# A change to a kernel

A Trainium2 kernel in raw Bass. Each change is traced through the code before it is run; then its result is given, and at the end why.

## The inputs

From the reference program:

~~~python
D_MODEL = 2048
BATCH = 1
SEQ = 512
DEPTH = 1
D_MIX = D_MODEL
HEAD_DIM = 64
RWKV_WIDTH = D_MIX // 2
FOX_WIDTH = D_MIX - RWKV_WIDTH
RWKV_HEADS = RWKV_WIDTH // HEAD_DIM
FOX_HEADS = FOX_WIDTH // HEAD_DIM
DECAY_LORA = max(32, int(round(1.8 * D_MODEL ** 0.5 / 32)) * 32)
ICLR_LORA = max(32, int(round(1.8 * D_MODEL ** 0.5 / 32)) * 32)
GATE_LORA = max(32, int(round(0.6 * D_MODEL ** 0.8 / 32)) * 32)
RWKV_COLS = 3 * RWKV_WIDTH + DECAY_LORA + ICLR_LORA + GATE_LORA
FOX_COLS = 3 * FOX_WIDTH + FOX_HEADS
N_IN = RWKV_COLS + FOX_COLS
D_FF = -(-(8 * D_MODEL) // (3 * 256)) * 256
PLE_DIM = 256
BLOCK_Q = 128
RMS_EPS = 1e-6
GN_EPS = 64e-5
kernel_name = "rwkv7_fox_hybrid_layer"
~~~

The reference program's inputs, by name, type and shape:

~~~text
x: float32 [1, 512, 2048]
p: float32 [1, 1, 512, 256]
attn_norm_g: float32 [1, 2048]
w_in: float32 [1, 2048, 6608]
shift_mu: float32 [1, 3520]
w0: float32 [1, 1024]
w2: float32 [1, 96, 1024]
a0: float32 [1, 1024]
a2: float32 [1, 96, 1024]
g2: float32 [1, 256, 1024]
k_k: float32 [1, 1024]
k_a: float32 [1, 1024]
r_k: float32 [1, 16, 64]
lnx_g: float32 [1, 1024]
lnx_b: float32 [1, 1024]
q_norm_g: float32 [1, 64]
k_norm_g: float32 [1, 64]
fgate_b: float32 [1, 16]
w_out: float32 [1, 2048, 2048]
ffn_norm_g: float32 [1, 2048]
w_gate: float32 [1, 2048, 5632]
w_up: float32 [1, 2048, 5632]
w_down: float32 [1, 5632, 2048]
ple_proj: float32 [1, 256, 2048]
ple_norm_g: float32 [1, 2048]
ple_gate_norm_g: float32 [1, 2048]
ple_gate_w: float32 [1, 2048, 2048]
ple_gate_b: float32 [1, 2048]
~~~

## The kernel

This version passes the check below. Parts that the changes do not touch are left out, as marked.

~~~python
import math
import concourse.bass as bass
from concourse import mybir
F32 = mybir.dt.float32
F32R = mybir.dt.float32r
BF16 = mybir.dt.bfloat16
U32 = mybir.dt.uint32
ALU = mybir.AluOpType
ACT = mybir.ActivationFunctionType
AX = mybir.AxisListType
P = 128
SEQ = 512
D_MODEL = 2048
KT = D_MODEL // P
HALF = KT // 2
# ... lines 16 to 20 left out
LORA_SLABS = 4
GROUP_SLABS = 12
# ... lines 23 to 31 left out
LATE_SLABS = LATE * OUT_SLABS // KT
# ... lines 33 to 37 left out
N_PROJ = N_FFN + CHUNKS * CHUNK_SLABS
PROJ_SLABS = 2
# ... lines 40 to 46 stand in the diff
NC = SEQ // CH
ROUND_AT, SUBTRACT_AT = ((0, 8), (0, 3)), ((0, 8), (2, 4))
ITEMS_START, ITEM_STEPS = 5, 5
TAIL_TILES = [*range(6), *range(8, 14), 6, 7, 14, 15]
# ... lines 51 to 65 stand in the diff
    PAR[_name] = (sum(w for _, w in PAR.values()), _width)
N_PAR = sum(w for _, w in PAR.values())
MU_K, MU_R, MU_V, K_K, K_A, R_K, W0, A0, LN_G, LN_B = range(10)
NG_PAR = 10
def after(eng, sem, value):
    if not (isinstance(value, int) and value <= 0):
        eng.wait_ge(sem, value)
def layer(nc, d):
    sems = {}
    def S(name):
        if name not in sems:
            sems[name] = nc.alloc_semaphore(name)
        return sems[name]
    scratch = {}
    def own_wait(eng, place=1):
# ... lines 81 to 83 left out
        elif eng.engine == mybir.EngineType.Pool:
            nc.gpsimd.tensor_tensor(t[:, place:place + 1], t[:, 0:1], t[:, 0:1], ALU.add)
        else:
            nc.scalar.activation(t[:, 1:2], t[:, 0:1], ACT.Copy)
    f32 = lambda name, shape: nc.dram_tensor(name, shape, F32)
    y_dram = f32("y_scratch", [KT, P, SEQ]).ap()
    c_dram = f32("c_scratch", [2, 16, SEQ]).ap()
# ... lines 91 to 99 stand in the diff
    raw = sb("raw", [P, 2, HALF * P])
    w_hi = sb("w_hi", [P, 4, HALF * P], F32R)
    w_lo = sb("w_lo", [P, 4, HALF * P], F32R)
# ... lines 103 to 112 left out
    at[0] = first
# ... lines 114 to 122 left out
    at[0] = first
# ... lines 124 to 128 left out
    at[0] = shared
# ... lines 130 to 135 left out
    rstd_h = sb("rstd_h", [P, SEQ])
    at[0] = shared
# ... lines 138 to 141 left out
    u_t = sb("u_t", [P, SEQ + 1])
    t1 = sb("t1", [P, SEQ])
    t2 = sb("t2", [P, SEQ])
# ... lines 145 to 156 left out
    at[0] = last_keys
    cf = sb("cf", [P, 2, SEQ])
    at[0] = overlay
    acc_x = sb("acc_x", [P, 2, SEQ])
    at[0] = overlay
# ... lines 162 to 166 left out
    at[0] = after_keys
# ... lines 168 to 171 left out
    at[0] = after_keys + 4 * 4 * NC * CH
# ... lines 173 to 175 left out
    at[0] = after_keys + 4 * 2 * NC * CH
# ... lines 177 to 181 left out
    at[0] = after_keys
    x_raw = sb("x_raw", [P, KT, SEQ])
    sqx = sb("sqx", [P, 4, SEQ])
    after_start = at[0]
    at[0] = after_probs
# ... lines 187 to 189 left out
    bonus = sb("bonus", [P, 2, SEQ])
# ... lines 191 to 197 left out
    g_par = sb("g_par", [P, 2, NG_PAR])
    st_scale = sb("st_scale", [P, 2, NC])
# ... lines 200 to 205 stand in the diff
        a, w = PAR[name]
        return par[:, a:a + w]
    def const(c, n=P):
        return consts[:, c:c + n]
# ... lines 210 to 214 left out
    raw_landed = [S("raw_landed_first_half"), S("raw_landed_second_half")]
    hi_ready, lo_ready, weights_used = S("hi_ready"), S("lo_ready"), S("weights_used")
    tile_evacuated = S("tile_evacuated")
    ring_slots = lambda n_par, half: 2 * n_par + half
    def load_slab(sp, n, src, cols=(HALF * P, HALF * P), start=0):
        for half in range(2):
            after(sp, lo_ready, 2 * n + half - 1)
            sp.dma_start(raw[:, half, 0:cols[half]], src[:, start + sum(cols[:half]):start + sum(cols[:half + 1])]
                         ).then_inc(raw_landed[half], 16)
    def round_slab(act, n, par2, cols=(HALF * P, HALF * P), halves=(0, 1)):
        for half in halves:
            act.wait_ge(raw_landed[half], 16 * (n + 1))
            after(act, weights_used, 2 * n + half - 3)
            nc.scalar.activation(w_hi[:, ring_slots(par2, half), 0:cols[half]], raw[:, half, 0:cols[half]],
                                 ACT.Copy).then_inc(hi_ready, 1)
    def subtract_slab(dve, n, par2, cols=(HALF * P, HALF * P), halves=(0, 1)):
        for half in halves:
            dve.wait_ge(hi_ready, 2 * n + half + 1)
            s = ring_slots(par2, half)
            nc.vector.tensor_tensor(w_lo[:, s, 0:cols[half]], raw[:, half, 0:cols[half]],
                                    w_hi[:, s, 0:cols[half]].bitcast(F32), ALU.subtract).then_inc(lo_ready, 1)
# ... lines 236 to 242 left out
    def multiply_slab(pe, n, par2, x_hi, x_lo, kts=(HALF, HALF), side=None, bank=None, input_ready=None, used=None):
# ... lines 244 to 246 left out
        kt = 0
        for half in range(2):
# ... lines 249 to 266 left out
    def both_heads(out, weights, moving, start, stop, done=None, cross=False):
        for h in range(2):
            ins = nc.tensor.matmul(out[hp(h + cross)], weights[hp(h)], moving[hp(h)], start=start, stop=stop,
# ... lines 270 to 275 stand in the diff
        if kind == 0 and kt == 8:
            if ft == 0:
# ... lines 278 to 280 left out
                if not (isinstance(g, int) and g == 0):
# ... lines 282 to 286 left out
            nc.tensor.matmul(aux[:], w2a2[0:LORA, 0, tok(ft)], tanh_w[0:LORA, :], start=True, stop=True
                             ).then_inc(S("z_done"), 1)
        if kind == 0 and kt == 10:
            pe.wait_ge(S("sigmoid_z_ready"), f + 1)
            nc.tensor.matmul(aux[:], w2a2[0:LORA, 1, tok(ft)], xa_t[0:LORA, :], start=True, stop=True
                             ).then_inc(S("a_done"), 1)
        if kind == 1 and kt == 5:
# ... lines 294 to 303 stand in the diff
        pe.wait_ge(S("v_mixed"), f + 1)
        pe.wait_ge(S("bonus_ready"), f + 1)
        yield
        for c in range(NC):
            both_heads(aux[:, chunk(c)], t2[:, chunk(c)], ident, True, True, S("v_turned") if c == NC - 1 else None)
    def pe_fox_values(pe, g, ft):
        pe.wait_ge(tile_evacuated, LORA_SLABS + GROUP_SLABS * g + GROUP_SLABS - 1 + ft)
        for tt in range(TT):
# ... lines 312 to 331 stand in the diff
    def pe_finish(pe, s, kt, gp):
        if s != 0:
            return
        if kt in (1, 2):
            ft = kt - 1
            pe.wait_ge(S("Y_ready"), NC * gp + NC)
            nc.tensor.matmul(mean_bank[ft][:], const(C_BLK), AR[:, ft, 1, :], start=True, stop=True
# ... lines 339 to 342 left out
        if kt in (4, 5):
# ... lines 344 to 347 left out
        if kt in (7, 9):
# ... lines 349 to 540 left out
    def act_rwkv_prep(act, s, kt, g):
        ft, kind = s // 3, s % 3
        f = 2 * g + ft
        gp_col = lambda c: g_par[:, ft, c:c + 1]
        if kind == 0 and kt == 8:
            act.wait_ge(S("z_done"), f + 1)
            act.wait_ge(S("g_par_landed"), 16 * (g + 1))
            nc.scalar.activation(sg_t[:], aux[:], ACT.Sigmoid, bias=gp_col(W0)).then_inc(S("sigmoid_z_ready"), 1)
        if kind == 0 and kt == 10:
            act.wait_ge(S("a_done"), f + 1)
            nc.scalar.activation(a_t[:], aux[:], ACT.Sigmoid, bias=gp_col(A0)).then_inc(S("a_ready"), 1)
# ... lines 552 to 561 left out
        if kind == 1 and kt == 1:
            act.wait_ge(S("k_mixed"), f + 1)
            nc.scalar.activation(t1[:], t2[:], ACT.Square, scale=gp_col(K_K)).then_inc(S("k_square_ready"), 1)
        if kind == 1 and kt == 6:
            act.wait_ge(S("k_sum_ready"), f + 1)
# ... lines 567 to 576 stand in the diff
    def act_values(act, g, ft):
        act.wait_ge(S("v_turned"), 2 * (2 * g + ft + 1))
        nc.scalar.activation(v_st[:, :, ft, :], aux[:].rearrange("p (t c) -> p t c", t=NC), ACT.Copy
                             ).then_inc(S("v_st_ready"), 1)
    def act_fox_values(act, gf, ft):
        act.wait_ge(S("fox_v_turned"), gf + 1)
# ... lines 583 to 598 stand in the diff
            act_fox_values(act, 2 * g, 0)
    def act_finish(act, s, kt, gp):
# ... lines 601 to 604 left out
        if kt in (2, 3):
# ... lines 606 to 638 left out
    def act_recurrence(act, s, kt, g):
        st = slot_of(s, kt)
        c, k = chain_step(st)
        if st in X_SLOTS:
            m = X_SLOTS.index(st)
            for half in range(2):
                act.wait_ge(S("X_done"), 2 * (4 * g + 2 * m + half + 1))
                nc.scalar.activation(X_t[:, half * NC:(half + 1) * NC, :], by_chunk(level_bank[half][:]), ACT.Copy
                                     ).then_inc(S("X_ready"), 1)
        if k == 0:
            act.wait_ge(S("R0_done"), 2 * (NC * g + c + 1))
            if c == 0:
                act.wait_ge(S("B_turned"), 2 * ((NC - 1) * g + 1))
            nc.scalar.activation(R0_t[:], by_chunk(b3[:, 0:2 * CH]), ACT.Copy).then_inc(S("R0_ready"), 1)
            if c == 0:
                act_turned_B(act, g, c)
                act_turned_K(act, g, c)
        if k == U_AT:
            act.wait_ge(S("U_done"), 2 * (NC * g + c + 1))
            nc.scalar.activation(U_t[:], by_chunk(b7[:, 0:2 * CH]), ACT.Copy).then_inc(S("U_ready"), 1)
            if c < NC - 2:
                act_turned_B(act, g, c + 1)
        if k == STATE_AT:
            act.wait_ge(S("Y_done"), 2 * (NC * g + c + 1))
            nc.scalar.activation(AR[:, :, 1, chunk(c)], by_chunk(y_bank[c % 2][:, 0:2 * CH]), ACT.Copy
                                 ).then_inc(S("Y_ready"), 1)
            if c < NC - 2:
                act_turned_K(act, g, c + 1)
    def act_turned_B(act, g, c):
        act.wait_ge(S("B_turned"), 2 * ((NC - 1) * g + c + 1))
        nc.scalar.activation(bk_tok[:, c % 2, 0], by_chunk(b3[:, 2 * CH:4 * CH]), ACT.Copy
                             ).then_inc(S("B_tok_ready"), 1)
    def act_turned_K(act, g, c):
        act.wait_ge(S("K_turned"), 2 * ((NC - 1) * g + c + 1))
        nc.scalar.activation(bk_tok[:, c % 2, 1], by_chunk(b7[:, 2 * CH:4 * CH]), ACT.Copy
                             ).then_inc(S("K_tok_ready"), 1)
# ... lines 675 to 686 stand in the diff
            dve.wait_ge(S("fox_v_turned"), 2 * g)
        evacuate(dve, n, psum[(s - 1) % 2]).then_inc(tile_evacuated, 1)
        if kind == 1:
# ... lines 690 to 697 stand in the diff
        if kind == 0:
            if ft == 1:
                dve.wait_ge(S("v_turned"), 2 * f)
            after(dve, S("bonus_v_ready"), f)
            nc.vector.scalar_tensor_tensor(out=t2[:], in0=t1[:], scalar=gp_col(MU_K), in1=u_t[:, 1:SEQ + 1],
                                           op0=ALU.mult, op1=ALU.add).then_inc(S("k_mixed"), 1)
        if kind == 1:
            if ft == 0 and not (isinstance(g, int) and g == 0):
                dve.wait_ge(S("y_rwkv_stored"), 32 * g)
            nc.vector.scalar_tensor_tensor(out=AR[:, ft, 1, :], in0=t1[:], scalar=gp_col(MU_R),
                                           in1=u_t[:, 1:SEQ + 1], op0=ALU.mult, op1=ALU.add
                                           ).then_inc(S("r_mixed"), 1)
            dve.wait_ge(S("r_mixed"), f + 1)
            nc.vector.scalar_tensor_tensor(out=t1[:], in0=AR[:, ft, 1, :], scalar=gp_col(R_K), in1=t2[:],
# ... lines 712 to 723 stand in the diff
        gp_col = lambda c: g_par[:, ft, c:c + 1]
        if kind == 0 and kt == 9:
            dve.wait_ge(S("sigmoid_z_ready"), f + 1)
            after(dve, S("R_ready"), f)
            for c in range(NC):
                ins = nc.vector.tensor_tensor_scan(d_t[:, chunk(c)], ones[:, 0:CH], sg_t[:, chunk(c)], 0.0, ALU.mult,
# ... lines 730 to 735 left out
            nc.vector.tensor_tensor(d3, d3, mid[:].unsqueeze(2).to_broadcast([P, NC, CH]), ALU.subtract
                                    ).then_inc(S("d_ready"), 1)
# ... lines 738 to 743 stand in the diff
        if kind == 1 and kt == 9:
            dve.wait_ge(S("k_rnorm_ready"), f + 1)
            dve.wait_ge(S("decays_ready"), f + 1)
            nc.vector.scalar_tensor_tensor(out=t1[:], in0=t2[:], scalar=gp_col(K_K), in1=t1[:],
                                           op0=ALU.mult, op1=ALU.mult).then_inc(S("key_step"), 1)
            dve.wait_ge(S("key_step"), 6 * f + 1)
            nc.vector.scalar_tensor_tensor(out=AR[:, ft, 0, :], in0=t1[:], scalar=-1.0, in1=sg_t[:],
                                           op0=ALU.mult, op1=ALU.mult).then_inc(S("key_step"), 1)
        if kind == 1 and kt == 10:
            dve.wait_ge(S("key_step"), 6 * f + 2)
            nc.vector.tensor_tensor(t1[:], t1[:], a_t[:], ALU.mult).then_inc(S("key_step"), 1)
            dve.wait_ge(S("key_step"), 6 * f + 3)
            nc.vector.tensor_tensor(B_t[:, ft, :], t1[:], pi_t[:], ALU.mult).then_inc(S("key_step"), 1)
# ... lines 757 to 762 left out
        if kind == 1 and kt == 12:
            dve.wait_ge(S("key_step"), 6 * f + 6)
            nc.vector.tensor_tensor(K_t[:, ft, :], t2[:], pi_t[:], ALU.mult).then_inc(S("K_ready"), 1)
    def dve_arrival_fox(dve, s, g):
        n = LORA_SLABS + GROUP_SLABS * g + s - 1
        c = s - 7
        if c >= 1:
            if c <= 4:
                dve.wait_ge(S("fox_qk_ready"), 4 * g + c)
# ... lines 772 to 780 stand in the diff
                ps = slice(HD * hh, HD * hh + HD)
                ins = nc.vector.scalar_tensor_tensor(out=dst[0:HD, 2 * (c % 2) + hh, :], in0=u_t[ps, 1:SEQ + 1],
                                                     scalar=gain[ps, :], in1=t2[ps, :], op0=ALU.mult, op1=ALU.mult)
# ... lines 784 to 787 left out
        if kt in (1, 2):
# ... lines 789 to 793 left out
        if kt in (7, 10):
# ... lines 795 to 804 left out
        if kt in (8, 11):
# ... lines 806 to 810 left out
    def dve_attention(dve, s, kt, gp):
# ... lines 812 to 822 left out
        if q is not None and q % (2 * TT) == 2 * TT - 1:
            j = q // TT
            dve.wait_ge(S("pv_done"), 4 * gp + j + 1)
# ... lines 826 to 832 stand in the diff
        st = slot_of(s, kt)
        if st == LN_SLOT:
            nc.vector.tensor_copy(ln_par[:], g_par[:, :, LN_G:LN_B + 1]).then_inc(S("ln_kept"), 1)
# ... lines 836 to 860 left out
        if last_step == SB - 2 + SB % 2:
            dve.wait_ge(S("solve_step"), 28 * g + 28)
            nc.vector.tensor_tensor(solved[:, 0], block_t[:], const(C_I16, SB * SB).rearrange("p (r c) -> p r c", c=SB),
                                    ALU.add).then_inc(S("blocks_solved"), 1)
# ... lines 865 to 893 left out
    def pool_rwkv_prep(pool, s, kt, g):
        if s % 3 == 0 and kt == 11:
            pool.wait_ge(S("d_ready"), 2 * g + s // 3 + 1)
            nc.gpsimd.tensor_tensor(sg_t[:], d_t[:], sg_t[:], ALU.subtract).then_inc(S("d_prev_ready"), 1)
    def pool_attention(pool, s, kt, gp):
        q = attention_item(s, kt, "scale")
        if q is not None:
# ... lines 901 to 903 left out
            nc.gpsimd.tensor_scalar(probs[:, q % 2, 0:n], probs[:, q % 2, 0:n], small[:, 12 + q % 2:13 + q % 2],
                                    1.0, ALU.mult, ALU.mult).then_inc(S("probs_normed"), 1)
# ... lines 906 to 915 left out
        half, p = divmod(c, NC // 2)
# ... lines 917 to 931 left out
    def dve_arrival_lora(dve, m):
# ... lines 933 to 938 left out
        evacuate(dve, m, lora_bank[m]).then_inc(tile_evacuated, 1)
        dve.wait_ge(S("shift_ready"), m + 1)
# ... lines 941 to 948 left out
        if m == 0:
# ... lines 950 to 954 left out
            nc.vector.scalar_tensor_tensor(out=cf[fs, 1, :], in0=cf[fs, 0, :], scalar=-1.0, in1=cf[fs, 0, :],
                                           op0=ALU.mult, op1=ALU.max).then_inc(S("forget_step"), 1)
            dve.wait_ge(S("forget_log_step"), 2)
            nc.vector.scalar_tensor_tensor(out=cf[fs, 1, :], in0=cf[fs, 0, :], scalar=0.0, in1=cf[fs, 1, :],
                                           op0=ALU.min, op1=ALU.subtract).then_inc(S("forget_step"), 1)
# ... lines 960 to 967 left out
            nc.vector.tensor_scalar(cf[fs, 1, :], cf[fs, 0, :], -1.0, None, ALU.mult).then_inc(S("c_ready"), 1)
    def act_arrival_lora(act, m):
        if m == 0:
            act.wait_ge(S("lora_mixed"), 1)
            nc.scalar.activation(tanh_w[0:LORA, :], t2[0:LORA, :], ACT.Tanh).then_inc(S("tanh_ready"), 1)
# ... lines 973 to 977 left out
        if m >= 2:
            act.wait_ge(S("lora_mixed"), m)
            nc.scalar.activation(sig_g[:, m - 2, :], t2[:], ACT.Sigmoid).then_inc(S("sig_g_ready"), 1)
    def pool_arrival_lora(pool, m):
        pool.wait_ge(tile_evacuated, m + 1)
        nc.gpsimd.tensor_tensor(t1[:], u_t[:, 0:SEQ], u_t[:, 1:SEQ + 1], ALU.subtract).then_inc(S("shift_ready"), 1)
    def hn_steps(gain):
# ... lines 985 to 996 left out
        def on_pool(pool, idx):
            pool.wait_ge(S("h_squared"), idx + 1)
            nc.gpsimd.tensor_tensor(acc_h[:], acc_h[:], sq_s[:], ALU.add).then_inc(S("h_summed"), 1)
# ... lines 1000 to 1025 left out
    slab_of = lambda g, s: LORA_SLABS + GROUP_SLABS * g + s
    ffn_base = lambda c: N_FFN + CHUNK_SLABS * c
    down_base = lambda c: N_FFN + CHUNK_SLABS * c + 2 * CF
    with nc.Block() as block:
        @block.sync
# ... lines 1031 to 1043 stand in the diff
            sp.dma_start(consts[:], d["consts"]).then_inc(S("consts_landed"), 16)
            sp.dma_start(id16[:], d["id16"]).then_inc(S("consts_landed"), 16)
            def load_params(g):
                sp.dma_start(g_par[:], d["g_params"][g]).then_inc(S("g_par_landed"), 16)
            def load_lora(g):
                for i, w in enumerate(("w2", "a2")):
# ... lines 1050 to 1114 left out
            sp.wait_ge(tile_evacuated, N_OUT)
# ... lines 1116 to 1118 left out
            for i in range(4):
                sp.dma_start(h_t[:, 4 * i:4 * i + 4, :], x_quarter(i)).then_inc(S(f"x_landed_{i}"), 16)
# ... lines 1121 to 1143 left out
        def _(pe):
            for n in range(LORA_SLABS):
                def side(kt):
                    if n == 2 and kt == HALF:
                        pe.wait_ge(S("consts_landed"), 32)
# ... lines 1149 to 1174 left out
            for i in range(EARLY):
                for j in range(2):
                    tail(2 * i + j)
                    if i == 0:
                        pe.wait_ge(tile_evacuated, N_OUT - 1 + j)
# ... lines 1180 to 1197 left out
            for u in range(LATE_SLABS):
                n = N_LATE + u
                for r in range(LATE):
# ... lines 1201 to 1203 left out
                    if o < 2:
                        pe.wait_ge(tile_evacuated, N_LATE - 1 + o)
# ... lines 1206 to 1240 left out
            for u in range(PROJ_SLABS):
                for r in range(PROJ_TILES):
                    tile = N_PROJ + PROJ_TILES * u + r
                    pe.wait_ge(tile_evacuated, tile - 1)
# ... lines 1245 to 1250 left out
                if u == 0:
                    pe.wait_ge(S("h_summed"), 2 * KT + 2)
                    pe.wait_ge(S("norm_ready"), NORM_FFN)
                    nc.tensor.matmul(aux[:], ones[:], acc_h[:], start=True, stop=True).then_inc(S("norm_summed"), 1)
            def gate_slab(o, j, first):
                def side(kt):
                    if first and kt == 15:
                        pe.wait_ge(S("e_summed"), KT)
                        pe.wait_ge(S("norm_ready"), NORM_GATE)
# ... lines 1260 to 1270 left out
        def _(act):
            act.wait_ge(S("par_landed"), 16)
            nc.scalar.activation(scratch[mybir.EngineType.Activation][:, 0:2], par[:, 0:2], ACT.Copy)
            for kt in range(KT):
                if kt in (0, 6):
# ... lines 1276 to 1282 stand in the diff
            for kt in range(KT):
                if kt in (8, 12):
                    round_slab(act, 2, 0, halves=(kt // 12,))
                if kt >= 4:
                    act.wait_ge(S("x_summed_dve" if kt % 2 == 0 else "x_summed_pool"), kt // 2 - 1)
                nc.scalar.activation(sqx[:, kt % 4, :], x_raw[:, kt, :], ACT.Square
                                     ).then_inc(S("x_squared_even" if kt % 2 == 0 else "x_squared_odd"), 1)
            def rstd(dst, norm):
                act.wait_ge(S("norm_summed"), norm)
                nc.scalar.activation(dst[:], aux[:], ACT.Ln, scale=1.0 / D_MODEL, bias=cb(CB_RMS)
                                     ).then_inc(S("norm_logged"), 1)
                act.wait_ge(S("norm_logged"), norm)
                nc.scalar.activation(dst[:], dst[:], ACT.Exp, scale=-0.5).then_inc(S("norm_ready"), 1)
            act.wait_ge(S("ones_landed"), 32)
            round_slab(act, 3, 1)
            rstd(rstd_x, NORM_X)
            act_arrival_lora(act, 0)
# ... lines 1300 to 1305 stand in the diff
                        act_arrival_lora(act, LORA_SLABS - 1)
                    for kt in range(KT):
                        if s < 6:
                            if gp is not None:
                                act_attention(act, s, kt, gp)
# ... lines 1311 to 1318 stand in the diff
            def cut(i):
                if i < EARLY:
                    act.wait_ge(S(f"y_landed_{i // 3}"), 16)
                elif i < 14:
                    act.wait_ge(S("y_rwkv_ready"), 2 * GROUPS)
                else:
                    act.wait_ge(S("o_ready"), 2 * (GROUPS - 1) + i - 13)
                if i == EARLY:
                    act.wait_ge(weights_used, 2 * N_OUT)
                nc.scalar.activation(in_hi[:, i, :], tail_source(i), ACT.Copy).then_inc(S("in_hi_ready"), 1)
            round_slab(act, N_OUT + 1, 1, halves=(0,))
# ... lines 1330 to 1358 left out
            def gate_up_pair(c, i, last):
                for j in range(2):
# ... lines 1361 to 1363 left out
                    if j == 0:
                        act.wait_ge(tile_evacuated, n + 1)
                        nc.scalar.activation(silu_s[:], gate_s[:], ACT.Silu).then_inc(S("silu_ready"), 1)
                    else:
                        act.wait_ge(S("act_product_ready"), t + 1)
                        nc.scalar.activation(act_hi[:, i, :], up_s[:], ACT.Copy).then_inc(S("act_hi_ready"), 1)
# ... lines 1370 to 1376 left out
            for k in range(2):
                nc.scalar.activation(p_hi[:, k, :], p_raw[:, k, :], ACT.Copy).then_inc(S("p_hi_ready"), 1)
# ... lines 1379 to 1381 left out
            pairs(act, CF, lambda i, last: gate_up_pair(CHUNKS - 1, i, last))
            pairs(act, OUT_SLABS // 2, lambda i, last: down_pair(CHUNKS - 1, i, last, True))
# ... lines 1384 to 1397 stand in the diff
                if isinstance(o, int) and o == 0:
                    rstd(rstd_e, NORM_E)
                act.wait_ge(tile_evacuated, TILE_GATE + o + 1)
# ... lines 1401 to 1410 left out
        def _(dve):
# ... lines 1412 to 1434 left out
            nc.vector.tensor_scalar(qg8[:], gain_of("q_g"), HD ** -0.5, None, ALU.mult).then_inc(S("q_gain_ready"), 1)
            dve.wait_ge(S("ones_landed"), 32)
            dve.wait_ge(S("consts_landed"), 32)
# ... lines 1438 to 1447 left out
            def group(g, gp):
                for s in range(GROUP_SLABS):
# ... lines 1450 to 1458 left out
                    for kt in range(KT):
                        if s < 6:
# ... lines 1461 to 1472 stand in the diff
                nc.vector.tensor_tensor(in_lo[:, i, :], tail_source(i), in_hi[:, i, :].bitcast(F32), ALU.subtract
                                        ).then_inc(S("in_ready"), 1)
            subtract_slab(dve, N_OUT + 1, 1, halves=(0,))
            for i in range(AHEAD):
                cut(i)
            dve_arrival_fox(dve, GROUP_SLABS, GROUPS - 1)
            def add_to_residual(o, n, j):
                dve.wait_ge(weights_used, 2 * n + 2)
                nc.vector.tensor_tensor(h_t[:, o, :], h_t[:, o, :], psum[j][:], ALU.add).then_inc(tile_evacuated, 1)
            for st in range(TAIL_SLOTS):
                m, kt = tail_slab_at(st)
                if kt == 0:
                    for o in ((0, 1) if m == 0 else (m + 1,)):
                        if o % 4 == 0:
                            dve.wait_ge(S(f"x_landed_{o // 4}"), 32)
# ... lines 1488 to 1500 left out
            for i in range((2 + TAIL_SLABS) // 4, 4):
                dve.wait_ge(S(f"x_landed_{i}"), 32)
# ... lines 1503 to 1529 left out
            def gate_up_pair(c, i, last):
                for j in range(2):
# ... lines 1532 to 1535 left out
                    if j == 0:
                        nc.vector.tensor_tensor(gate_s[:], psum[0][:], rstd_h[:], ALU.mult
                                                ).then_inc(tile_evacuated, 1)
                    else:
                        dve.wait_ge(S("low_part_ready"), 2 + t)
                        nc.vector.tensor_tensor(up_s[:], psum[1][:], rstd_h[:], ALU.mult
                                                ).then_inc(tile_evacuated, 1)
                        dve.wait_ge(tile_evacuated, n + 1)
# ... lines 1544 to 1567 left out
            for u in range(PROJ_SLABS):
                for r in range(PROJ_TILES):
                    t = PROJ_TILES * u + r
                    if r % 4 == 3:
                        dve.wait_ge(weights_used, 2 * (N_PROJ + u) + r // 4 + 1)
# ... lines 1573 to 1582 stand in the diff
                    subtract_slab(dve, n + 2, j)
                if isinstance(o, int) and o == 0:
                    dve.wait_ge(S("norm_ready"), NORM_GATE)
                    dve.wait_ge(S("norm_ready"), NORM_E)
                if not (isinstance(o, int) and o == 0):
                    dve.wait_ge(S("out_ready"), o)
                nc.vector.scalar_tensor_tensor(out=up_s[:], in0=e_t[:, o, :], scalar=gain_of("ple_g")[:, o_col(o)],
                                               in1=rstd_e[:], op0=ALU.mult, op1=ALU.mult).then_inc(S("e_ready"), 1)
                dve.wait_ge(weights_used, 2 * n + 2)
                nc.vector.tensor_tensor(gate_s[:], psum[j][:], rstd_h[:], ALU.mult
                                        ).then_inc(tile_evacuated, 1)
                dve.wait_ge(S("gate_ready"), o + 1)
                dve.wait_ge(S("e_ready"), o + 1)
                nc.vector.tensor_tensor(up_s[:], up_s[:], silu_s[:], ALU.mult).then_inc(S("gated"), 1)
                dve.wait_ge(S("gated"), o + 1)
                nc.vector.tensor_tensor(h_t[:, o, :], h_t[:, o, :], up_s[:], ALU.add).then_inc(S("out_ready"), 1)
# ... lines 1599 to 1606 left out
        def _(pool):
# ... lines 1608 to 1618 left out
            nc.gpsimd.memset(u_t[:, 0:1], 0.0).then_inc(S("u_column_cleared"), 1)
# ... lines 1620 to 1624 left out
            pool.wait_ge(S("consts_landed"), 32)
# ... lines 1626 to 1643 left out
            pool.wait_ge(S("o_stored"), 32 * (GROUPS - 1) + 1)
            for i in range(4):
                pool.wait_ge(S("x_used"), 4 * (GROUPS - 1) + i + 1)
                pool.dma_start(in_lo[:, 3 * i:3 * i + 3, :].bitcast(F32),
                               y_dram[y_at(3 * i):y_at(3 * i) + 3].rearrange("k p t -> p k t")
                               ).then_inc(S(f"y_landed_{i}"), 16)
            for s in range(6):
                for kt in range(KT):
                    pool_attention(pool, s, kt, GROUPS - 1)
            pool.wait_ge(S("in_ready"), 2 * KT)
            nc.gpsimd.memset(acc_h[:], 0.0).then_inc(S("h_summed"), 1)
# ... lines 1655 to 1664 left out
            for o in range(KT):
                pool.wait_ge(S("e_squared"), o + 1)
                after(pool, S("e_summed"), o)
                nc.gpsimd.tensor_tensor(acc_e[:], acc_e[:], sq_e[:, o % 2, :], ALU.add).then_inc(S("e_summed"), 1)
# ... lines 1669 to 1677 left out
def kernel(x, p, attn_norm_g, w_in, shift_mu, w0, w2, a0, a2, g2, k_k, k_a, r_k, lnx_g, lnx_b, q_norm_g,
# ... lines 1679 to 1693 left out
        for ft in range(2):
            c = P * (2 * g + ft)
            parts += [wi[:, RW + c:RW + c + P], wi[:, c:c + P], wi[:, 2 * RW + c:2 * RW + c + P]]
        for kind in range(3):
# ... lines 1698 to 1702 left out
    w_mix = np.concatenate([tiles(np.concatenate(parts, 1)), w_out_tiles, w_late.reshape(LATE_SLABS, P, D_MODEL)])
# ... lines 1704 to 1739 left out
        "w_mix": w_mix, "w_gu": gu, "w_down": down, "ple_proj": proj, "ple_gate": tiles(A(ple_gate_w)),
# ... lines 1741 to 1753 left out
~~~

## The check

Each version is built for the chip and then run in the instruction-level simulator with its race detector on. The run must end, and the outputs must be finite and agree with the reference within bounds. A version can fail by a data race, a semaphore race, a deadlock, NaN or inf, wrong values, a read of memory that it has not written, or a refusal by the build. The simulator fills memory that was never written with NaN and refuses most reads of bytes that still belong to an earlier tile.

## Change 1, to the kernel above

~~~diff
--- before.py
+++ after.py
@@ -40,7 +40,7 @@
 PROJ_TILES = 8
 N_GATE = N_PROJ + PROJ_SLABS
 TILE_GATE = N_PROJ + PROJ_SLABS * PROJ_TILES
-GATE_CUT_AT = (5, 8, 12, 15)
+GATE_CUT_AT = (5, 8, 13)
 CH = 64
 SB = 16
 LEVELS = 2
@@ -51,15 +51,20 @@
 PARTS = {"scores": 0, "exp": 1, "scale": 2, "turn": 10, "values": 12}
 GRAM_SLOTS = (1, 3, 5, 7)
 SOLVE_SLOT, SOLVE_RATE = 19, 2
-X_SLOTS, D_SLOTS = (42, 47), (44, 49)
-CHAIN_SLOT, CHAIN_STEP = 52, 5
+X_SLOTS, D_SLOTS = (43, 48), (45, 50)
+CHAIN_SLOT, CHAIN_STEP = 53, 5
+MIX_AT = 9
 U_AT, STATE_AT = 2, 3
+BONUS_AT = 11
+FOX_SUM_AT, FOX_LN_AT, FOX_EXP_AT, FOX_QK_AT = (8, 6, 6, 5), (9, 7, 8, 7), (9, 7, 10, 9), (10, 8, 11, 10)
 NORM_X, NORM_FFN, NORM_GATE, NORM_E = 1, 2, 3, 4
 DECAY = math.exp(-0.5)
 RMS_EPS, GN_EPS = 1e-6, 64e-5
 C_ID, C_ONE, C_BLK, C_I64, C_MASK, C_LEVEL = 0, P, 2 * P, 3 * P, 3 * P + CH, 3 * P + 3 * CH
 C_I16 = C_LEVEL + 2 * LEVELS * CH
 C_COL = C_I16 + SB * SB
+SIZES = {"low": (SEQ,), "high": (SEQ,), "high_pair": (2, SEQ)}
+X_LOADS = range(0, 2), range(2, 4), range(4, 8), range(8, 12), range(12, KT)
 PAR = {}
 for _name, _width in (("attn_g", 16), ("ffn_g", 16), ("gate_g", 16), ("ple_g", 16), ("gate_b", 16),
                       ("mu", 4), ("f_bias", 1), ("q_g", 1), ("k_g", 1)):
@@ -91,9 +96,13 @@
     blocks_dram = f32("blocks_scratch", [P // SB, SB, SB, SB]).ap()
     solved_dram = f32("solved_scratch", [P // SB, 2, SB, SB, SB]).ap()
     at = [(nc.sbuf_base + 63) // 64 * 64]
+    home = {}
+    def rounded(name, of):
+        return nc.alloc_sbuf_tensor_at(f"{name}_of_{of}", [P, *SIZES[name]], F32R, offset=home[of])
     def sb(name, shape, dt=F32):
         size = math.prod(shape[1:]) * (2 if dt == BF16 else 4)
         t = nc.alloc_sbuf_tensor_at(name, shape, dt, offset=at[0])
+        home[name] = at[0]
         at[0] += (size + 31) // 32 * 32
         assert at[0] <= nc.sbuf_usable_end, (name, at[0], nc.sbuf_usable_end)
         return t
@@ -200,6 +209,9 @@
     ln_par = sb("ln_par", [P, 2, 2])
     mid = sb("mid", [P, NC])
     small = sb("small", [P, 64])
+    blocks_r = sb("blocks_r", [P, P], F32R)
+    t1_low, t2_high = rounded("low", "t1"), rounded("high", "t2")
+    bonus_high = rounded("high_pair", "bonus")
     psum = [nc.alloc_psum_tensor(f"bank{i}", [P, SEQ], F32) for i in range(8)]
     aux, b3, b4, b5, b6, b7 = psum[2:]
     def gain_of(name):
@@ -270,6 +282,9 @@
                                    skip_group_check=True)
             if done is not None:
                 ins.then_inc(done, 1)
+    def pe_block_sum(high, low):
+        nc.tensor.matmul(aux[:], blocks_r[:], high, start=True, stop=False)
+        return nc.tensor.matmul(aux[:], blocks_r[:], low, start=False, stop=True)
     def pe_rwkv_prep(pe, s, kt, g):
         ft, kind = s // 3, s % 3
         f = 2 * g + ft
@@ -294,10 +309,12 @@
             pe.wait_ge(S("k_square_ready"), f + 1)
             pe.wait_ge(S("a_ready"), f + 1)
             nc.tensor.matmul(aux[:], const(C_BLK), t1[:], start=True, stop=True).then_inc(S("k_sum_done"), 1)
-        if kind == 2 and kt == 4:
-            pe.wait_ge(S("rk_ready"), f + 1)
+        if kind == 2 and kt == BONUS_AT:
+            if isinstance(g, int) and f == 0:
+                pe.wait_ge(S("blocks_rounded"), 1)
+            pe.wait_ge(S("rk_low_ready"), f + 1)
             pe.wait_ge(S("k_sum_ready"), f + 1)
-            nc.tensor.matmul(aux[:], const(C_BLK), t1[:], start=True, stop=True).then_inc(S("bonus_done"), 1)
+            pe_block_sum(bonus_high[:, ft, :], t1_low[:]).then_inc(S("bonus_done"), 1)
         if s == 3 and kt == 4:
             yield from pe_values(pe, 2 * g)
     def pe_values(pe, f):
@@ -312,20 +329,17 @@
             last = nc.tensor.transpose(aux[:, tok(tt)], u_t[:, 1 + tt * P:1 + (tt + 1) * P], const(C_ID))
         last.then_inc(S("fox_v_turned"), 1)
     def pe_fox_prep(pe, s, kt, g):
-        if kt != 4 or s < 6:
-            return
-        if s == 6:
+        if s == 6 and kt == MIX_AT + 4:
             yield from pe_values(pe, 2 * g + 1)
-            return
         c = s - 7
-        if c < 4:
-            pe.wait_ge(S("fox_square_ready"), 4 * g + c + 1)
+        if 0 <= c < 4 and kt == FOX_SUM_AT[c]:
+            pe.wait_ge(S("fox_square_low_ready"), 4 * g + c + 1)
             if c == 0:
                 pe.wait_ge(S("v_st_ready"), 2 * g + 2)
             else:
                 pe.wait_ge(S("fox_rstd_ready"), 4 * g + c)
-            nc.tensor.matmul(aux[:], const(C_BLK), t1[:], start=True, stop=True).then_inc(S("fox_sum_done"), 1)
-        else:
+            pe_block_sum(t2_high[:], t1_low[:]).then_inc(S("fox_sum_done"), 1)
+        if c == 4 and kt == 4:
             pe.wait_ge(S("fox_rstd_ready"), 4 * g + 4)
             pe_fox_values(pe, g, 0)
     mean_bank, var_bank, gate_bank = (b5, b6), (b7, b5), (b6, b7)
@@ -567,10 +581,13 @@
             nc.scalar.activation(t1[:], t1[:], ACT.Ln, scale=2.0 ** 16).then_inc(S("k_log_ready"), 1)
             act.wait_ge(S("k_log_ready"), f + 1)
             nc.scalar.activation(t1[:], t1[:], ACT.Exp, scale=-0.5, bias=cb(CB_KK)).then_inc(S("k_rnorm_ready"), 1)
-        if kind == 2 and kt == 5:
-            act.wait_ge(S("bonus_done"), f + 1)
+        if kind == 2 and kt == BONUS_AT - 6:
+            act.wait_ge(S("rk_ready"), f + 1)
             if not (isinstance(g, int) and g == 0):
                 act.wait_ge(S("y_plus_bonus"), 2 * g)
+            nc.scalar.activation(bonus_high[:, ft, :], t1[:], ACT.Copy).then_inc(S("rk_high_ready"), 1)
+        if kind == 2 and kt == BONUS_AT + 1:
+            act.wait_ge(S("bonus_done"), f + 1)
             nc.scalar.activation(bonus[:, ft, :], aux[:], ACT.Copy).then_inc(S("bonus_ready"), 1)
         if s == 3 and kt == 5:
             act_values(act, g, 0)
@@ -583,16 +600,19 @@
         nc.scalar.activation(fv_tok[:, :, tok(ft)], aux[:].rearrange("p (t c) -> p t c", t=TT), ACT.Copy
                              ).then_inc(S("fox_v_tok_ready"), 1)
     def act_fox_prep(act, s, kt, g):
-        if s == 6 and kt == 5:
+        if s == 6 and kt == MIX_AT + 5:
             act_values(act, g, 1)
         c = s - 7
         if 0 <= c < 4 and kt == 2:
             act.wait_ge(tile_evacuated, LORA_SLABS + GROUP_SLABS * g + s)
             nc.scalar.activation(t1[:], u_t[:, 1:SEQ + 1], ACT.Square).then_inc(S("fox_square_ready"), 1)
-        if 0 <= c < 4 and kt == 5:
+            act.wait_ge(S("fox_square_ready"), 4 * g + c + 1)
+            nc.scalar.activation(t2_high[:], t1[:], ACT.Copy).then_inc(S("fox_square_high_ready"), 1)
+        if 0 <= c < 4 and kt == FOX_LN_AT[c]:
             act.wait_ge(S("fox_sum_done"), 4 * g + c + 1)
             nc.scalar.activation(t2[:], aux[:], ACT.Ln, scale=1.0 / HD, bias=cb(CB_RMS)
                                  ).then_inc(S("fox_log_ready"), 1)
+        if 0 <= c < 4 and kt == FOX_EXP_AT[c]:
             act.wait_ge(S("fox_log_ready"), 4 * g + c + 1)
             nc.scalar.activation(t2[:], t2[:], ACT.Exp, scale=-0.5).then_inc(S("fox_rstd_ready"), 1)
         if c == 4 and kt == 5:
@@ -675,12 +695,13 @@
     def evacuate(dve, n, bank):
         dve.wait_ge(weights_used, 2 * n + 2)
         return nc.vector.tensor_tensor(u_t[:, 1:SEQ + 1], bank[:], rstd_x[:], ALU.mult)
+    def dve_shift(dve, n):
+        dve.wait_ge(tile_evacuated, n + 1)
+        nc.vector.tensor_tensor(t1[:], u_t[:, 0:SEQ], u_t[:, 1:SEQ + 1], ALU.subtract).then_inc(S("shift_ready"), 1)
     def dve_arrival_rwkv(dve, s, g):
         n = LORA_SLABS + GROUP_SLABS * g + s - 1
         ft, kind = (s - 1) // 3, (s - 1) % 3
         f = 2 * g + ft
-        a = 6 * g + s - 1
-        gp_col = lambda c: g_par[:, ft, c:c + 1]
         if s == 1 and isinstance(g, int) and g == 0:
             dve.wait_ge(S("lora_mixed"), LORA_SLABS - 1)
         if s == 1 and not (isinstance(g, int) and g == 0):
@@ -690,8 +711,13 @@
             dve.wait_ge(S("K_ready"), f + 1)
         if kind == 2:
             dve.wait_ge(S("bonus_done"), f + 1)
-        dve.wait_ge(tile_evacuated, n + 1)
-        nc.vector.tensor_tensor(t1[:], u_t[:, 0:SEQ], u_t[:, 1:SEQ + 1], ALU.subtract).then_inc(S("shift_ready"), 1)
+        if s < 6:
+            dve_shift(dve, n)
+    def dve_mix_rwkv(dve, s, g):
+        ft, kind = (s - 1) // 3, (s - 1) % 3
+        f = 2 * g + ft
+        a = 6 * g + s - 1
+        gp_col = lambda c: g_par[:, ft, c:c + 1]
         if s == 1:
             dve.wait_ge(S("g_par_landed"), 16 * (g + 1))
         dve.wait_ge(S("shift_ready"), LORA_SLABS + a + 1)
@@ -712,12 +738,19 @@
                                            op0=ALU.mult, op1=ALU.mult).then_inc(S("rk_ready"), 1)
             dve.wait_ge(S("rk_ready"), f + 1)
             nc.vector.tensor_tensor(AR[:, ft, 1, :], AR[:, ft, 1, :], d_t[:], ALU.mult).then_inc(S("R_ready"), 1)
-        if kind == 2:
-            nc.vector.scalar_tensor_tensor(out=t2[:], in0=t1[:], scalar=gp_col(MU_V), in1=u_t[:, 1:SEQ + 1],
-                                           op0=ALU.mult, op1=ALU.add).then_inc(S("v_mixed"), 1)
-            dve.wait_ge(S("v_mixed"), f + 1)
-            dve.wait_ge(S("bonus_ready"), f + 1)
-            nc.vector.tensor_tensor(bonus[:, ft, :], bonus[:, ft, :], t2[:], ALU.mult).then_inc(S("bonus_v_ready"), 1)
+        if kind == 2 and ft == 0:
+            dve_mix_values(dve, g, 0)
+    def dve_mix_values(dve, g, ft):
+        f = 2 * g + ft
+        if ft == 1:
+            dve.wait_ge(S("shift_ready"), LORA_SLABS + 3 * f + 3)
+        nc.vector.scalar_tensor_tensor(out=t2[:], in0=t1[:], scalar=g_par[:, ft, MU_V:MU_V + 1],
+                                       in1=u_t[:, 1:SEQ + 1], op0=ALU.mult, op1=ALU.add).then_inc(S("v_mixed"), 1)
+        dve.wait_ge(S("v_mixed"), f + 1)
+        dve.wait_ge(S("bonus_ready"), f + 1)
+        nc.vector.tensor_tensor(bonus[:, ft, :], bonus[:, ft, :], t2[:], ALU.mult).then_inc(S("bonus_v_ready"), 1)
+    def low_part(high):
+        return nc.vector.tensor_tensor(t1_low[:], t1[:], high.bitcast(F32), ALU.subtract)
     def dve_rwkv_prep(dve, s, kt, g):
         ft, kind = s // 3, s % 3
         f = 2 * g + ft
@@ -738,6 +771,9 @@
             dve.wait_ge(S("d_ready"), f + 1)
             nc.vector.tensor_tensor(small[:, 0:NC - 1], d3[:, 0:NC - 1, CH - 1], mid[:, 1:NC], ALU.add
                                     ).then_inc(S("st_exponent_ready"), 1)
+        if kind == 2 and kt == BONUS_AT - 5:
+            dve.wait_ge(S("rk_high_ready"), f + 1)
+            low_part(bonus_high[:, ft, :]).then_inc(S("rk_low_ready"), 1)
         if kind == 1 and kt == 5:
             dve.wait_ge(S("k_sum_done"), f + 1)
             nc.vector.tensor_scalar(t1[:], aux[:], 1e-24, None, ALU.max).then_inc(S("k_sum_ready"), 1)
@@ -772,9 +808,17 @@
         if c == 5:
             dve.wait_ge(S("fox_v_turned"), 2 * g + 1)
         evacuate(dve, n, psum[(s - 1) % 2]).then_inc(tile_evacuated, 1)
+    def dve_fox_low(dve, s, kt, g):
+        c = s - 7
+        if 0 <= c < 4 and kt == 3:
+            dve.wait_ge(S("fox_square_high_ready"), 4 * g + c + 1)
+            low_part(t2_high[:]).then_inc(S("fox_square_low_ready"), 1)
     def dve_fox_prep(dve, s, kt, g):
+        if s == 6 and kt == MIX_AT:
+            dve_shift(dve, LORA_SLABS + GROUP_SLABS * g + 5)
+            dve_mix_values(dve, g, 1)
         c = s - 7
-        if 0 <= c < 4 and kt == 6:
+        if 0 <= c < 4 and kt == FOX_QK_AT[c]:
             dve.wait_ge(S("fox_rstd_ready"), 4 * g + c + 1)
             dst, gain = (q_aug, qg8) if c < 2 else (k_aug, gain_of("k_g"))
             for hh in range(2):
@@ -826,7 +870,7 @@
             if j == 1:
                 dve.wait_ge(S("o_stored"), 32 * gp + 1)
             nc.vector.tensor_copy(o_t[:, j // 2, :], b7[:]).then_inc(S("o_ready"), 1)
-    LN_SLOT = 9
+    LN_SLOT = 13
     def level_mask(m, lower):
         return repeated(C_LEVEL + (2 * m + lower) * CH, CH, NC).bitcast(U32)
     def dve_recurrence(dve, s, kt, g):
@@ -1031,13 +1075,12 @@
         def _(sp):
             sp.dma_start(par[:], d["params"]).then_inc(S("par_landed"), 16)
             x_quarter = lambda i: d["xT"][4 * i:4 * i + 4].rearrange("k p t -> p k t")
-            for i in range(KT // 2):
-                if i in (0, 2):
-                    half = i // 2
-                    sp.dma_start(raw[:, half, :], d["w_mix"][0][:, half * HALF * P:(half + 1) * HALF * P]
-                                 ).then_inc(raw_landed[half], 16)
-                sp.dma_start(x_raw[:, 2 * i:2 * i + 2, :], d["xT"][2 * i:2 * i + 2].rearrange("k p t -> p k t")
-                             ).then_inc(S(f"x_landed_{i}"), 16)
+            for i, kts in enumerate(X_LOADS):
+                if i < 2:
+                    sp.dma_start(raw[:, i, :], d["w_mix"][0][:, i * HALF * P:(i + 1) * HALF * P]
+                                 ).then_inc(raw_landed[i], 16)
+                sp.dma_start(x_raw[:, kts[0]:kts[-1] + 1, :],
+                             d["xT"][kts[0]:kts[-1] + 1].rearrange("k p t -> p k t")).then_inc(S(f"x_landed_{i}"), 16)
             load_slab(sp, 1, d["w_mix"][1])
             sp.dma_start(ones[:], d["consts"][:, C_ONE:C_ONE + P]).then_inc(S("ones_landed"), 16)
             sp.dma_start(ccol[:], d["consts"][:, C_COL:C_COL + 8]).then_inc(S("ones_landed"), 16)
@@ -1276,7 +1319,7 @@
                     round_slab(act, 0, 0, halves=(kt // 6,))
                 if kt == 12:
                     round_slab(act, 1, 1, halves=(0,))
-                act.wait_ge(S(f"x_landed_{kt // 2}"), 16)
+                act.wait_ge(S(f"x_landed_{[kt in kts for kts in X_LOADS].index(True)}"), 16)
                 nc.scalar.activation(in_hi[:, kt, :], x_raw[:, kt, :], ACT.Copy, scale=gain_of("attn_g")[:, kt:kt + 1]
                                      ).then_inc(S("in_hi_ready"), 1)
             round_slab(act, 1, 1, halves=(1,))
@@ -1300,6 +1343,8 @@
             round_slab(act, 4, 0)
             act_arrival_lora(act, 1)
             act_arrival_lora(act, 2)
+            act.wait_ge(S("consts_landed"), 32)
+            nc.scalar.activation(blocks_r[:], const(C_BLK), ACT.Copy).then_inc(S("blocks_rounded"), 1)
             def group(g, gp):
                 for s in range(GROUP_SLABS):
                     if s == 0 and gp is None:
@@ -1311,8 +1356,8 @@
                                 act_finish(act, s, kt, gp)
                             act_rwkv_prep(act, s, kt, g)
                         else:
+                            act_recurrence(act, s, kt, g)
                             act_fox_prep(act, s, kt, g)
-                            act_recurrence(act, s, kt, g)
                         if kt in ROUND_AT[s < 6]:
                             round_slab(act, slab_of(g, s) + 1, (s + 1) % 2, halves=(ROUND_AT[s < 6].index(kt),))
             group_loop(act, group)
@@ -1384,14 +1429,15 @@
             for u in range(PROJ_SLABS):
                 for r in range(PROJ_TILES):
                     t = PROJ_TILES * u + r
+                    if t in GATE_CUT_AT:
+                        k = GATE_CUT_AT.index(t)
+                        round_slab(act, N_GATE + k // 2, k // 2, halves=(k % 2,))
+                    if t == PROJ_TILES + 1:
+                        rstd(rstd_h, NORM_GATE)
                     act.wait_ge(tile_evacuated, N_PROJ + t + 1)
                     after(act, S("e_summed"), t - 1)
                     nc.scalar.activation(sq_e[:, t % 2, :], e_t[:, t, :], ACT.Square).then_inc(S("e_squared"), 1)
-                    if t in GATE_CUT_AT:
-                        k = GATE_CUT_AT.index(t)
-                        round_slab(act, N_GATE + k // 2, k // 2, halves=(k % 2,))
-                    if t == PROJ_TILES:
-                        rstd(rstd_h, NORM_GATE)
+            round_slab(act, N_GATE + 1, 1, halves=(1,))
             def gate_slot(o, j, last):
                 if not last:
                     round_slab(act, N_GATE + o + 2, j)
@@ -1461,12 +1507,15 @@
                             if gp is not None:
                                 dve_attention(dve, s, kt, gp)
                                 dve_finish(dve, s, kt, gp)
+                            if s > 0 and kt == 0:
+                                dve_mix_rwkv(dve, s, g)
                             dve_rwkv_prep(dve, s, kt, g)
                             cut_next_slab(s, kt, g)
                         else:
+                            dve_fox_low(dve, s, kt, g)
+                            dve_recurrence(dve, s, kt, g)
                             cut_next_slab(s, kt, g)
                             dve_fox_prep(dve, s, kt, g)
-                            dve_recurrence(dve, s, kt, g)
             group_loop(dve, group)
             def cut(i):
                 dve.wait_ge(S("in_hi_ready"), KT + i + 1)
@@ -1573,10 +1622,10 @@
                     else:
                         dve.wait_ge(S("proj_done"), 3 * (t // 4) + t % 4 + 1)
                     nc.vector.tensor_copy(e_t[:, t, :], psum[(N_PROJ + t) % 2][:]).then_inc(tile_evacuated, 1)
-                    if t - 1 in GATE_CUT_AT:
-                        k = GATE_CUT_AT.index(t - 1)
+                    if t - 2 in GATE_CUT_AT[:2]:
+                        k = GATE_CUT_AT.index(t - 2)
                         subtract_slab(dve, N_GATE + k // 2, k // 2, halves=(k % 2,))
-            subtract_slab(dve, N_GATE + 1, 1, halves=(1,))
+            subtract_slab(dve, N_GATE + 1, 1)
             def gate_slot(o, j, last):
                 n = N_GATE + o
                 if not last:
~~~

### Trace

1. Hunks in order.
   - `GATE_CUT_AT` goes from four entries to three.
   - `X_SLOTS`, `D_SLOTS` and `CHAIN_SLOT` move by one, and the `FOX_*_AT`, `MIX_AT`, `BONUS_AT` tables appear.
   - `home`/`rounded` give F32R aliases of `t1`, `t2`, `bonus`; `blocks_r` is new (512 bytes per partition).
   - `pe_block_sum` makes two F32R matmuls into `aux` for bonus and fox sums.
   - ACT gains the high parts, DVE the low parts. Shift, mix and value mix are split.
   - `LN_SLOT` goes 9 to 13.
   - x loads become five DMAs on `x_landed_0..4`.
   - Recurrence moves ahead of fox work on ACT and DVE; the gate cut order in the projection changes.

2. Aliases and space. `home[name] = at[0]` is stored before `at[0]` grows, so `t1_low`, `t2_high`, `bonus_high` lie on the bytes of `t1`, `t2` and `bonus`, with equal sizes (2048, 2048, 4096 bytes). `blocks_r` adds 512 bytes after `small`; the total cannot be formed because the layout lines are left out. `sb` asserts the end.

3. Operand legality. `blocks_r`, `t1_low`, `t2_high` and `bonus_high` are all F32R, each written by ACT Copy or DVE subtract into an F32R tensor, so both matmul operands have one dtype. The output is `aux`, 512 fp32, one bank. The first matmul starts and the second stops, back to back on PE, so nothing else opens a group in that bank between them. The PSUM page of the Trainium skill says the first matmul clears the written bits and the second adds where they are set; that gives high + low. Block entries of 1 round exactly, so precision is kept.

4. `blocks_r` before its read. ACT waits `consts_landed` 32, rounds, increments `blocks_rounded`. PE waits 1 at f = 0 with an integer g; later groups follow on the same PE queue. Closed for a first group traced with g = 0, as the existing `isinstance(g, int) and g == 0` tests assume.

5. Bonus at s = 2, f = 0. DVE at kt 0 writes `t1` and increments `rk_ready`. ACT at kt 5 waits `rk_ready` 1 and writes `bonus_high`. DVE at kt 6 waits `rk_high_ready` and subtracts in place. PE at kt 11 waits `rk_low_ready`. ACT at kt 12 waits `bonus_done` and overwrites `bonus`, so the matmul has read the high part. For g > 0 the `y_plus_bonus` wait of 2g moved to the earlier write at kt 5, which is the right place.
   Does `t1` change too early? `dve.wait_ge(S("bonus_done"), f + 1)` at arrival s = 3 precedes `dve_shift`. The PE also waits `k_sum_ready`, so the former `aux` contents have been read.

6. Values. For ft 0, DVE at s = 3 kt 0 waits `bonus_ready` 1, given at s = 2 kt 12; PE turns at kt 4. For ft 1, arrival s = 6 evacuates only, as `if s < 6` skips the shift. At kt 9 `dve_shift(LORA_SLABS + 12g + 5)` waits `tile_evacuated` LORA_SLABS + 12g + 6, which that arrival gave. `shift_ready` wanted is LORA_SLABS + 3(2g+1) + 3 = LORA_SLABS + 6g + 6, six shifts per group. PE turns at kt 13, ACT copies at kt 14, all ahead of s = 7. No cycle.

7. Is `g_par` reloaded before MU_V is read at s = 6 kt 9? The `X_SLOTS` to chain end span 43 to 92 fits 96 slots starting at s = 6, so slot 13 is s = 6 kt 13. `ln_kept` therefore comes after `v_mixed`, which DVE itself waits for. The move of `LN_SLOT` covers this read. The load's own wait is in a left-out line. Weight cuts in this phase occur at kt 0 and 8 only, so four slots of delay block no cut in that slab.

8. Fox c = 0 (s = 7). ACT kt 2 waits `tile_evacuated` of the s = 7 tile, squares into `t1`, waits for itself, writes `t2_high`. Old readers of `t2`: the PE turn, closed by ACT's own `v_turned` wait at s = 6 kt 14. DVE's bonus multiply was issued ahead of the evacuation whose increment is waited for. The Trainium skill describes VectorE as strict FIFO, the next op waiting for the pipe to empty unless it is not held, and same-engine reads after writes as needing a wait; here a finished read precedes another engine's write, since ACT waits for the increment of the later evacuation. Not a fault.
   DVE kt 3 subtracts, PE kt 8 sums, ACT kt 9 Ln after `fox_sum_done` (so `t2_high` and `t1_low` are free), Exp, DVE kt 10 gains.

9. Fox c = 1, 2, 3. Sum/Ln/Exp/gain slots are 6/7/7/8, 6/8/10/11, 5/7/9/10: always in order and after kt 3. The overwrite of `t2` at c + 1 is closed by `fox_qk_ready` 4g + c + 1 before the evacuation that ACT waits for. `aux` reuse is closed by `fox_rstd_ready` 4g + c. At s = 6, c = -1 and the ranges reject it; c = 4 runs only the kt 4 block.

10. Engine order. At s = 9 kt 5 the chain starts (slot 53). ACT and DVE run recurrence first, fox later. Fox work at kt depends on other engines at strictly earlier kt, or on Ln in the same ACT slot, so putting recurrence first makes no backward edge in printed lines. The PE order of recurrence against fox is left out. `dve_fox_low` at kt 3 needs ACT kt 2 only. Mixing at kt 0 after attention is before ACT's `k_mixed` wait at kt 1.

11. x loads. kt 0–1, 2–3, 4–7, 8–11, 12–15 map to 0..4, covering 16 tiles. Later reloads use names 0..3 and wait 32: 16 + 16 holds. Other waits on 5..7 would be in left-out lines; the printed ACT wait was converted.

12. Gate cut. With N = `N_PROJ`, `N_GATE` = N + 2.
    - ACT t = 5: first half needs `weights_used` 2N + 1, the fourth projection tile (t = 3). PE t = 3 needs evacuation through t = 1. DVE subtracts at t = 7.
    - ACT t = 8: second half needs 2N + 2 (t = 7, evacuation through t = 5). DVE subtracts at t = 10; PE tiles up to 9 need only earlier evacuations.
    - ACT t = 13: third half needs 2N + 3 (t = 11); its raw load needs `lo_ready` 2N_GATE + 1, given at DVE t = 7.
    - After the loop: the fourth needs 2N + 4 (t = 15) and raw after `lo_ready` 2N_GATE + 2, given at t = 10. DVE subtracts both halves after its loop.

13. Is order across halves kept? `hi_ready` and `lo_ready` still rise half by half in slab order. `rstd(rstd_h, NORM_GATE)` at t = 9 still follows the square of t = 8; PE's sum is issued after tile 7 and needs no e square. No deadlock.

14. No fault is found. The riskiest access is `t1_low` over `t1` beside the high part: `rk_high_ready`, `fox_square_high_ready` and the `bonus_done`/`fox_sum_done` waits close it. Doubt remains in the left-out SBUF layout, SP waits and PE order. The forecast is a pass.

Verdict before the run: it passes the check (chance of passing: 82 in 100).

### Result

The version passed the check. It also gave the right result on a Trainium2 chip.

## Why change 1 passed

A near version deadlocked:

~~~text
DeadlockException: Deadlock detected!
simulate(): machine quiescent with 8 timeline(s) still parked — deadlock:
  The program has branches, so an instruction said to be still to come may never run.
  Core 0: PE is stuck at I-1214 (EventSemaphore, just before kernel.py:285): blocks_rounded (Sem155) is 0 and must be >= 1. Nothing found on this core adds to it.
  Core 0: SP is stuck at I-190 (DMACopy, kernel.py:233): lo_ready (Sem103) is 16 and must be >= 17. DVE I-7824 (TensorTensor, kernel.py:245) would add 1, but comes 6 instructions after I-7814, where DVE is stuck; 119 more instructions would add to it.
[cut]
~~~

From that version to this one (the hunks that bear on the fault; 5 others are left out):

~~~diff
--- before.py
+++ after.py
@@ -1344,4 +1344,6 @@
             act_arrival_lora(act, 1)
             act_arrival_lora(act, 2)
+            act.wait_ge(S("consts_landed"), 32)
+            nc.scalar.activation(blocks_r[:], const(C_BLK), ACT.Copy).then_inc(S("blocks_rounded"), 1)
             def group(g, gp):
                 for s in range(GROUP_SLABS):
~~~

The place that could most easily break is the new F32R operand `blocks_r`. `pe_block_sum` reads it in both matmuls, and only one instruction writes it. That instruction is the second of the added ACT pair: `act.wait_ge(S("consts_landed"), 32)`, then the Copy of `const(C_BLK)` into `blocks_r` with `.then_inc(S("blocks_rounded"), 1)`.

PE holds its first bonus sum behind `pe.wait_ge(S("blocks_rounded"), 1)` at f = 0. Later sums follow on the same PE queue. The target 32 is the full count of the two DMAs, `consts` and `id16`, at 16 each. ACT issues the Copy before `group`, so it waits on nothing that PE gives inside the groups.

The near version lacks those two ACT lines. Its message names the pair: PE stuck at I-1214, `blocks_rounded` (Sem155) 0 and needed as 1, "Nothing found on this core adds to it". SP's stall at `lo_ready` 16 of 17 is likely a consequence: DVE, which would add to it, is itself parked at I-7814. The rule comes from the code and the message: a wait needs an increment somewhere in the program.

The aliases also hold. `rk_low_ready` and `fox_square_low_ready` hold PE until the low part is written, and `bonus_done` and `fox_sum_done` hold ACT's overwrite until the sums are finished.

The trace in hindsight. The forecast was right. Step 4 decided it: it found the single writer of `blocks_r`, its increment and PE's wait; the writer and its increment are what the near version lacks. Step 14 ranked the `t1_low` alias as riskier; the near run shows the missing writer as a real failure.

Step 9 is false in "c = 4 runs only the kt 4 block": `act_fox_prep` also has `if c == 4 and kt == 5:`. Nothing depends on the slip. Steps 1 and 10 put recurrence ahead of all fox work on DVE, but the new DVE order calls `dve_fox_low` before `dve_recurrence`; only `dve_fox_prep` comes after it. This does no harm, since `dve_fox_low` at kt 3 waits only for ACT's kt 2 work.

Steps 5, 6, 7, 11 and 12 recount correctly. Step 2 left the space total open, and the build settles it. Steps 7, 10 and 11 leaned on left-out lines (the `g_par` load, PE's order, other `x_landed` waits); the passing run settles them for this check. Step 3's "entries of 1" is a guess, since the constants' values are not printed.

To carry over. When a change adds a wait on a new semaphore for a one-time prepared operand, find the printed instruction that writes the operand and increments the semaphore, and check that it is issued before anything that depends on the waiter.
